# A change to a kernel

A Trainium2 kernel in raw Bass. Each change is traced through the code before it is run; then its result is given, and at the end why.

## The inputs

From the reference program:

~~~python
D_MODEL = 1024
BATCH = 1
SEQ = 256
DEPTH = 2
N_META = 16
GRID_W = 64
NORM_EPS = 1e-6
SC_WIDTH = D_MODEL // 2
SC_KERNEL = 3
GLA_HEADS = 4
GLA_DV = (D_MODEL // 2) // GLA_HEADS
GLA_DK = GLA_DV // 2
GLA_GATE_RANK = 16
GLA_GATE_TAU = 16.0
GLA_CHUNK = 64
MIX_SPLIT_SIZES = [SC_WIDTH] * 3 + [GLA_HEADS * GLA_DK] * 2 + [GLA_HEADS * GLA_DV] * 2 + [GLA_GATE_RANK] * 2
MIX_IN = sum(MIX_SPLIT_SIZES)
ATT_HEAD_DIM = 64
ATT_HEADS = D_MODEL // ATT_HEAD_DIM
ATT_KV_HEADS = 4
ATT_GROUP = ATT_HEADS // ATT_KV_HEADS
ATT_BLOCK = 128
ROPE_THETA = 10000.0
ATT_IN = ATT_HEADS * ATT_HEAD_DIM + 2 * ATT_KV_HEADS * ATT_HEAD_DIM
MOE_GROUPS = 4
MOE_EXPERTS_PER_GROUP = 8
N_EXPERTS = MOE_GROUPS * MOE_EXPERTS_PER_GROUP
MOE_TOP_K = 2
MOE_D_FF = 256
N_EVEN = (DEPTH + 1) // 2
N_ODD = DEPTH // 2
kernel_name = "hybrid_conv_gla_axialgqa_hmoe_encoder"
_drawn_inputs = setup_inputs
def setup_inputs(seed: int = 0) -> dict:
    key = jax.random.key(seed)
    ks = jax.random.split(key, 24)
    nrm = lambda k, shape, scale: jax.random.normal(k, shape, jnp.float32) * scale
    gain = lambda k, shape: 1.0 + 0.02 * jax.random.normal(k, shape, jnp.float32)
    D = D_MODEL
    return {
        "x": nrm(ks[0], (BATCH, SEQ, D), 1.0),
        "meta_tokens": nrm(ks[1], (N_META, D), 1.0),
        "norm_mix": gain(ks[2], (DEPTH, D)),
        "norm_ffn": gain(ks[3], (DEPTH, D)),
        "norm_final": gain(ks[4], (D,)),
        "sc_w_in": nrm(ks[5], (N_EVEN, D, MIX_IN), D ** -0.5),
        "sc_conv_w": nrm(ks[6], (N_EVEN, SC_KERNEL, SC_WIDTH), SC_KERNEL ** -0.5),
        "gla_w_gate_fwd": nrm(ks[7], (N_EVEN, GLA_GATE_RANK, GLA_HEADS * GLA_DK), GLA_GATE_RANK ** -0.5),
        "gla_b_gate_fwd": nrm(ks[8], (N_EVEN, GLA_HEADS * GLA_DK), 0.1),
        "gla_w_gate_bwd": nrm(ks[9], (N_EVEN, GLA_GATE_RANK, GLA_HEADS * GLA_DK), GLA_GATE_RANK ** -0.5),
        "gla_b_gate_bwd": nrm(ks[10], (N_EVEN, GLA_HEADS * GLA_DK), 0.1),
        "gla_norm_w": gain(ks[11], (N_EVEN, GLA_DV)),
        "sc_w_out": nrm(ks[12], (N_EVEN, SC_WIDTH + GLA_HEADS * GLA_DV, D), (SC_WIDTH + GLA_HEADS * GLA_DV) ** -0.5),
        "att_w_in": nrm(ks[13], (N_ODD, D, ATT_IN), D ** -0.5),
        "att_q_norm": gain(ks[14], (N_ODD, ATT_HEAD_DIM)),
        "att_k_norm": gain(ks[15], (N_ODD, ATT_HEAD_DIM)),
        "att_w_out": nrm(ks[16], (N_ODD, ATT_HEADS * ATT_HEAD_DIM, D), (ATT_HEADS * ATT_HEAD_DIM) ** -0.5),
        "moe_w_group": nrm(ks[17], (DEPTH, D, MOE_GROUPS), D ** -0.5),
        "moe_b_group": nrm(ks[18], (DEPTH, MOE_GROUPS), 0.01),
        "moe_w_expert": nrm(ks[19], (DEPTH, D, N_EXPERTS), D ** -0.5),
        "moe_b_expert": nrm(ks[20], (DEPTH, N_EXPERTS), 0.01),
        "moe_w_gate": nrm(ks[21], (DEPTH, N_EXPERTS, D, MOE_D_FF), D ** -0.5),
        "moe_w_up": nrm(ks[22], (DEPTH, N_EXPERTS, D, MOE_D_FF), D ** -0.5),
        "moe_w_down": nrm(ks[23], (DEPTH, N_EXPERTS, MOE_D_FF, D), MOE_D_FF ** -0.5),
    }
def setup_inputs(seed=0):
    import zlib
    import numpy as np
    out = dict(_drawn_inputs(seed))
    spreads = {}
    factors = {'norm_final': 2.876,
     'att_q_norm': 5.905,
     'att_k_norm': 8.0,
     'moe_b_group': 3.386,
     'moe_b_expert': 4.371}
    for name, (base, spread) in spreads.items():
        noise = np.random.default_rng([zlib.crc32(name.encode()), seed]).standard_normal(out[name].shape)
        drawn = base * np.exp(spread * noise) if base else spread * noise
        out[name] = __import__('jax').numpy.asarray(drawn.astype(out[name].dtype))
    for name, factor in factors.items():
        out[name] = (out[name] * factor).astype(out[name].dtype)
    return out
~~~

## The kernel

This version passes the check below. Parts that the changes do not touch are left out, as marked.

~~~python
import concourse.bass as bass
from concourse import mybir
from contextlib import ExitStack
def build_program(nc: bass.Bass, A: dict, out: bass.AP):
    f32 = mybir.dt.float32
    f32r = mybir.dt.float32r
    u32 = mybir.dt.uint32
    i32 = mybir.dt.int32
    ALU = mybir.AluOpType
    ACT = mybir.ActivationFunctionType
    X = mybir.AxisListType.X
    P = 128
    SEQ, D = A["x"].shape[1], A["x"].shape[2]
    NM = A["meta_tokens"].shape[0]
    T = NM + SEQ
    KC = D // P
    TILE_AT = [0, NM, NM + P]
    TILE_N = [NM, P, P]
# ... lines 19 to 21 left out
    G, EPG, F = 4, 8, 256
# ... lines 23 to 25 left out
    NORM_TILES = [[0, 1, 2], [0, 1, 2], [0, 1, 2], [1, 2], [1, 2]]
# ... lines 27 to 29 left out
    NMIX = [len(MIX0_COLS) + 2, len(MIX1_COLS) + 2]
    UNIT = 2048
    RING = 16
    MIX_RING = 8
    MIX_BUFS = 3
    SCRATCH = 15872
    NQ = G * EPG // 4
    SLOTS = 32
    ROUNDS = -(-T // SLOTS)
# ... lines 39 to 51 left out
    with ctx:
        def sb(name, shape, dt=f32):
            return ctx.enter_context(nc.sbuf_tensor(name, shape, dt))
        made = {}
        def sem(name):
            if name not in made:
                made[name] = ctx.enter_context(nc.semaphore(name))
            return made[name]
# ... lines 60 to 62 left out
        with ExitStack() as plain:
            ring = plain.enter_context(nc.sbuf_tensor("ring", [P, RING * UNIT], f32))
            hnT = plain.enter_context(nc.sbuf_tensor("hnT", [P, KC, T], f32))
# ... lines 66 to 113 left out
        ident = consts[:, 0:128]
# ... lines 115 to 119 left out
        before = consts[:, 640:768]
# ... lines 121 to 187 left out
        B = [ctx.enter_context(nc.psum_tensor(f"bank{i}", [P, W], f32)) for i in range(8)]
# ... lines 189 to 196 left out
        def upto(n):
            return sum(len(t) for t in NORM_TILES[:n])
        HN_BEFORE = [0, 3, 6, 6, 8]
        def hnT_count(n):
            return sum(len(t) * (1 if i % 2 else 2) for i, t in enumerate(NORM_TILES[:n]) if i != 2)
        MIX_READ = [[("k", 3), ("v", 3), ("r", 3), ("ax", 4), ("ac", 4), ("ab", 4), ("out0", 3), ("out0", 6)],
                    [("kv", 3), ("q1", 2), ("q2", 2), ("out1", 2), ("out1", 4)]]
        PROJ, total = {}, 0
        for kind, count in (("g", 1), ("q", 2), ("k", 3), ("v", 3), ("r", 3), ("ax", 4), ("ac", 4), ("ab", 4),
                            ("out0", 6), ("kv", 3), ("q1", 2), ("q2", 2), ("out1", 4)):
            PROJ[kind] = total
# ... lines 208 to 214 stand in the diff
            n = mix_unit(l, 0, 0) + u
            mine = n in MIX_POOL
            return ("mix_lo_pool" if mine else "mix_lo_dve"), sum((i in MIX_POOL) == mine for i in range(n + 1))
        def low_mix(eng, ops, l, u):
            n = mix_unit(l, 0, 0) + u
            slot = u % MIX_RING
            eng.wait_ge(sem("mix_hi"), n + 1)
            ops.tensor_tensor(mix_lo[slot][:, :], slots[slot], mix_buf(u)[:, :].bitcast(f32), ALU.subtract)\
               .then_inc(sem(mix_low_done(l, u)[0]), 1)
        def wait_mix_read(eng, l, b):
            kind, count = MIX_READ[l][b]
            eng.wait_ge(sem("proj_ps"), PROJ[kind] + count)
# ... lines 227 to 233 stand in the diff
            sp.dma_start(h[:, 2, :], A["x"][0, P:2 * P, :]).then_inc(sem("h_in"), 16)
            sp.dma_start(h[0:NM, 0, :], A["meta_tokens"]).then_inc(sem("h_in"), 16)
            sp.dma_start(gain[:, :], A["norm_mix"][0:1, :].broadcast_to([P, D])).then_inc(sem("gain0_in"), 16)
# ... lines 237 to 248 left out
            def unit(l, i):
                kind, e, half = UNITS[i]
                dst = slots[RING_ORDER[l][i % RING]]
                if kind == "gu":
                    gu = dst.rearrange("p (u c n) -> p u c n", u=2, c=4)
                    for u, name in enumerate(("moe_w_gate", "moe_w_up")):
# ... lines 255 to 259 left out
            def first_units0():
# ... lines 261 to 271 left out
                for i in range(4, 8):
                    if i % 2 == 0:
                        wait_mix_read(sp, 0, NMIX[0] - 2 + (i - 4) // 2)
                    unit(0, i)
            def first_units1():
# ... lines 277 to 284 left out
                    unit(1, i)
                for i in range(12, 16):
                    if i % 2 == 0:
# ... lines 288 to 294 stand in the diff
                for half in range(2):
                    mix_block(0, b, half)
            def rest_of_units(l):
# ... lines 298 to 302 left out
                more = sp.value_load(more_rounds[0:1, l:l + 1], min_val=0, max_val=ROUNDS - 1)
                with sp.If(more > 0):
                    with sp.Fori(0, more) as r:
# ... lines 306 to 311 left out
                return more
            first_units0()
            more0 = rest_of_units(0)
            for b in range(NMIX[1]):
# ... lines 316 to 323 left out
            for i in range(2):
                sp.wait_ge(sem("hn_ready"), HN_BEFORE[4] + i + 1)
# ... lines 326 to 328 left out
        def _(pool):
# ... lines 330 to 337 left out
            pool.dma_start(wgate[2 * RANK:2 * RANK + 1, 0:256], A["gla_b_gate_fwd"]).then_inc(sem("gla_params_in"), 16)
            pool.dma_start(wgate[2 * RANK:2 * RANK + 1, 256:512], A["gla_b_gate_bwd"]).then_inc(sem("gla_params_in"), 16)
            pool.dma_start(gla_gain[:, :], A["gla_norm_w"].broadcast_to([P, DV])).then_inc(sem("gla_params_in"), 16)
# ... lines 341 to 347 stand in the diff
                low_mix(pool, nc.gpsimd, 0, u)
                if u == 12:
                    low_mix(pool, nc.gpsimd, 0, 13)
# ... lines 351 to 360 left out
            for n in (1, 3, 4):
                src = {1: A["norm_ffn"][0:1, :], 3: A["norm_ffn"][1:2, :], 4: A["norm_final"].rearrange("(a n) -> a n", a=1)}[n]
                pool.wait_ge(sem("hn_ready"), HN_BEFORE[n])
                pool.dma_start(gain[:, :], src.broadcast_to([P, D])).then_inc(sem("gain_in"), 16)
                if n == 3:
                    low_mix(pool, nc.gpsimd, 1, 0)
                    low_mix(pool, nc.gpsimd, 1, 1)
                    pool.memset(pTm[:, :, :], 0.0).then_inc(sem("pool_step"), 1)
                    pool.memset(vm[:, :, :].rearrange("p a b -> p (a b)"), 0.0).then_inc(sem("pool_step"), 1)
                    low_mix(pool, nc.gpsimd, 1, 2)
                    pool.wait_ge(sem("kv_raw"), 3)
                    pool.dma_start(vm[32:32 + NM, 1, :], vm[0:NM, 0, :]).then_inc(sem("vm_in"), 16)
        def wait_h(eng, n, i, steps):
            tiles = len(NORM_TILES[n - 1]) if n else 3
# ... lines 375 to 378 left out
            else:
                eng.wait_ge(sem(f"h_added{n // 2 - 1}"), steps * NQ * 2 * tiles + (NQ - 1) * 2 * tiles + tiles + i + 1)
        def wait_hnT(eng, n):
            eng.wait_ge(sem("hnT_act"), hnT_count(n + 1))
            eng.wait_ge(sem("hnT_dve"), hnT_count(n + 1))
        @block.scalar
        def _(act):
            link = chain(act, "act_chain")
            def norm(n, steps=None):
                tiles = NORM_TILES[n]
                act.wait_ge(sem("clear"), 1)
                link(nc.scalar.activation(junk[:, 0:3], stats[:, n, 1, :], ACT.Sqrt))
                def root(i):
                    t = tiles[i]
                    m = TILE_N[t]
                    act.wait_ge(sem("norm_var"), upto(n) + i + 1)
                    nc.scalar.activation(stats[0:m, n, 2, t:t + 1], stats[0:m, n, 1, t:t + 1], ACT.Sqrt).then_inc(sem("norm_std"), 1)
# ... lines 396 to 403 stand in the diff
                    nc.scalar.activation(hn[0:m, t, :], h[0:m, t, :], ACT.Square,
# ... lines 405 to 418 stand in the diff
                    if i >= 1:
                        root(i - 1)
                root(len(tiles) - 1)
            def transposes_out(n):
                for i, t in enumerate(NORM_TILES[n]):
                    m = TILE_N[t]
                    for half in range(2):
                        act.wait_ge(sem("hnT_ps"), 2 * (HN_BEFORE[n] + i) + half + 1)
                        nc.scalar.activation(hnT_hi[:, 4 * half:4 * half + 4, TILE_AT[t]:TILE_AT[t] + m],
                                             B[half][:, :].rearrange("p (c n) -> p c n", c=4)[:, :, 0:m], ACT.Copy).then_inc(sem("hnT_act"), 1)
            def round_mix(l, b, half):
                u = 2 * b + half
                at = [x % MIX_RING for x in range(2 * NMIX[0])] if l else []
                at += [x % MIX_RING for x in range(u + 1)]
                act.wait_ge(sem(f"mix_w{at[-1]}"), 16 * at.count(at[-1]))
                if u >= MIX_BUFS:
                    b0, half0 = (u - MIX_BUFS) // 2, (u - MIX_BUFS) % 2
                    if half0 == 0:
                        act.wait_ge(sem("mix_used"), l * NMIX[0] + b0 + 1)
                    else:
# ... lines 439 to 446 stand in the diff
            act.wait_ge(sem("proj_ps"), PROJ["g"] + 1)
            nc.scalar.activation(gT[0:2 * RANK, :], B[2][0:2 * RANK, 0:T], ACT.Copy).then_inc(sem("g_ev"), 1)
            for m in range(2):
                act.wait_ge(sem("proj_ps"), PROJ["q"] + m + 1)
                nc.scalar.activation(qT[:, m, :], B[3 + m][:, 0:T], ACT.Copy, scale=DK ** -0.5).then_inc(sem("q_ev"), 1)
# ... lines 452 to 463 left out
            for t in range(3):
# ... lines 465 to 468 left out
                nc.scalar.activation(v[0:n, t, :], B[3 + t][0:n, :], ACT.Copy).then_inc(sem("v_ev"), 1)
            round_mix(0, 3, 0)
            for m in range(2):
                act.wait_ge(sem("kT_ps"), m + 1)
                nc.scalar.activation(kT[:, m, :], B[6 + m][:, 0:T], ACT.Copy).then_inc(sem("kT_ev"), 1)
# ... lines 474 to 480 left out
            for m in range(4):
# ... lines 482 to 485 left out
                nc.scalar.activation(z[:, m, 1:T + 1], B[6 + m % 2][:, 0:T], ACT.Copy).then_inc(sem("ax_ev"), 1)
# ... lines 487 to 500 left out
            nc.scalar.activation(hnT_hi[:, 0:4, :], ya[:, :, :], ACT.Copy).then_inc(sem("feat_hi"), 1)
# ... lines 502 to 513 left out
            def ybT_high(i, t):
                n = TILE_N[t]
                act.wait_ge(sem("ybT_ps"), i + 1)
                nc.scalar.activation(hnT_hi[:, 4:8, TILE_AT[t]:TILE_AT[t] + n],
                                     B[OUT_BANK[i]][:, :].rearrange("p (c n) -> p c n", c=4)[:, :, 0:n], ACT.Copy).then_inc(sem("feat_hi"), 1)
# ... lines 519 to 526 left out
            def moe(l):
                n = 1 + 2 * l
                norm(n)
                tiles = NORM_TILES[n]
                a, b = tiles[0], tiles[-1] + 1
                act.wait_ge(sem("logitsT_ps"), l + 1)
                nc.scalar.activation(logitsT[64:100, TILE_AT[a]:T], B[6][64:100, TILE_AT[a]:T], ACT.Copy).then_inc(sem("logitsT2"), 1)
# ... lines 534 to 537 left out
                def x_out(base, p):
                    for k in (0, 2):
                        act.wait_ge(sem(f"x_ps{l}"), 2 * base + 4 * p + k + 1)
                        nc.scalar.activation(xT[:, 2 * k:2 * k + 2, :], B[0][:, :].rearrange("p (c n) -> p c n", c=2), ACT.Copy).then_inc(sem(f"x_act{l}"), 1)
                def one_round(base):
                    x_out(base, 0)
                    for q in range(NQ):
                        act.wait_ge(sem(f"stage_done{l}"), 3 * base + 3 * q + 2)
                        nc.scalar.activation(act_g, B[2][:, 0:F], ACT.Silu).then_inc(sem(f"silu{l}"), 1)
                        act.wait_ge(sem(f"heT_ps{l}"), base + q + 1)
                        nc.scalar.activation(heT[:, :, :], B[3][:, 0:2 * P].rearrange("p (c n) -> p c n", c=2), ACT.Copy).then_inc(sem(f"heT{l}"), 1)
                        if q % 2 and q + 1 < NQ:
                            x_out(base, q // 2 + 1)
                        act.wait_ge(sem(f"stage_done{l}"), 3 * base + 3 * q + 3)
                        nc.scalar.activation(y[:, 0, :], B[5][:, :], ACT.Copy).then_inc(sem(f"y_act{l}"), 1)
                one_round(0)
                act.wait_ge(sem("rounds_known"), l + 1)
                more = act.value_load(more_rounds[0:1, l:l + 1], min_val=0, max_val=ROUNDS - 1)
# ... lines 556 to 577 left out
            def q_squares(n, i):
# ... lines 579 to 583 left out
                at = 16 + 16 * n + 8 * i
                head_root(4 + 2 * n + i, at, at + 8)
            def k_squares(nth, t):
# ... lines 587 to 591 left out
                if t:
                    nc.scalar.activation(vs[:, t, :], bank[:, 256:512], ACT.Copy, scale=stats[:, 2, 3, t:t + 1]).then_inc(sem("kv_raw"), 1)
                else:
                    act.wait_ge(sem("pool_step"), 5)
                    nc.scalar.activation(vm[0:n, 0, :], bank[0:n, 256:512], ACT.Copy, scale=stats[0:n, 2, 3, 0:1]).then_inc(sem("kv_raw"), 1)
# ... lines 597 to 600 left out
            nc.scalar.activation(parts, B[4][:, :], ACT.Copy).then_inc(sem("parts"), 1)
# ... lines 602 to 613 left out
            nc.scalar.activation(kT1[:, 0:2, NM:T], B[2][:, :].rearrange("p (a n) -> p a n", a=2), ACT.Copy).then_inc(sem("kT1_ev"), 1)
            act.wait_ge(sem("kT_ps"), 2 + 3)
            nc.scalar.activation(kT1[:, :, 0:NM], B[5][:, 0:KVH * NM].rearrange("p (a n) -> p a n", a=KVH), ACT.Copy).then_inc(sem("kT1_ev"), 1)
            def qT_out(n):
                act.wait_ge(sem("qT_ps"), 2 * n + 1)
                nc.scalar.activation(qT1[:, 4 * n:4 * n + 4, 0:P], B[[0, 4][n]][:, :].rearrange("p (c n) -> p c n", c=4), ACT.Copy).then_inc(sem("qT_act"), 1)
            qT_out(0)
            def exps(p):
                for i in range(2):
                    for o in range(2):
                        at = 16 + 16 * (p // 4) + 8 * i + 2 * (p % 4) + o
# ... lines 625 to 629 left out
                        nc.scalar.activation(probs[:, 4 * (p % 2) + 2 * i + o, :], B[2 * i + o][:, 0:T], ACT.Exp,
                                             bias=att_max[:, k:k + 1], scale=hstat[:, 3, at:at + 1],
                                             accum_out=att_sum[:, k:k + 1]).then_inc(sem("p_exp"), 1)
            def pT_out(p):
                if p >= 2:
                    act.wait_ge(sem("oT_ps"), p - 1)
                for o in range(2):
                    act.wait_ge(sem("pT_ps"), 3 * p + o + 1)
                    nc.scalar.activation(pT[:, 2 * (p % 2) + o, :], B[4 + o][:, :], ACT.Copy).then_inc(sem("pT_ev"), 1)
            def oT_high(p):
                act.wait_ge(sem("oT_ps"), p + 1)
                nc.scalar.activation(hnT_hi[:, p, 0:2 * P], B[7][:, 0:2 * P], ACT.Copy).then_inc(sem("feat_hi"), 1)
# ... lines 642 to 658 left out
        def _(dve):
            link = chain(dve, "dve_chain")
            def mean_square(n, i):
                t = NORM_TILES[n][i]
                m = TILE_N[t]
# ... lines 664 to 674 stand in the diff
                    dve.wait_ge(sem("gain0_in"), 16)
                nc.vector.scalar_tensor_tensor(hn[0:m, t, :], h[0:m, t, :], stats[0:m, n, 3, t:t + 1], gain[0:m, :],
                                               ALU.mult, ALU.mult).then_inc(sem("hn_ready"), 1)
            def norm_tile(n, i):
                mean_square(n, i)
                scale_tile(n, i)
            def norm(n):
                tiles = len(NORM_TILES[n])
                mean_square(n, 0)
                for i in range(tiles):
                    if i + 1 < tiles:
                        mean_square(n, i + 1)
                    scale_tile(n, i)
            def transposes_out(n):
                for i, t in enumerate(NORM_TILES[n]):
                    m = TILE_N[t]
                    for half in range(2):
                        part = slice(4 * half, 4 * half + 4)
                        dve.wait_ge(sem("hnT_act"), hnT_count(n) + 2 * i + half + 1)
                        nc.vector.tensor_tensor(hnT_lo[:, part, TILE_AT[t]:TILE_AT[t] + m],
                                                B[half][:, :].rearrange("p (c n) -> p c n", c=4)[:, :, 0:m],
                                                hnT_hi[:, part, TILE_AT[t]:TILE_AT[t] + m].bitcast(f32), ALU.subtract).then_inc(sem("hnT_dve"), 1)
            def turned(n, i):
# ... lines 698 to 705 stand in the diff
            norm(0)
            dve.wait_ge(sem("w_g_in"), 16)
# ... lines 708 to 713 stand in the diff
                if t == 2:
                    low_mix(dve, nc.vector, 0, 3)
                dve.wait_ge(sem("proj_ps"), PROJ["k"] + t + 1)
                nc.vector.tensor_copy(ktok[0:n, t, :], B[5 + t][0:n, 0:256]).then_inc(sem("k_ev"), 1)
# ... lines 718 to 722 left out
            low_mix(dve, nc.vector, 0, 5)
            dve.wait_ge(sem("gla_params_in"), 128)
            for t in range(3):
                n = TILE_N[t]
                if t == 2:
                    low_mix(dve, nc.vector, 0, 7)
# ... lines 729 to 731 left out
            low_mix(dve, nc.vector, 0, 9)
# ... lines 733 to 748 left out
            for m in range(4):
                if m == 3:
                    low_mix(dve, nc.vector, 0, 11)
# ... lines 752 to 805 left out
            def ybT_low(i, t):
                n = TILE_N[t]
                dve.wait_ge(sem("feat_hi"), 1 + i + 1)
                at = slice(TILE_AT[t], TILE_AT[t] + n)
                nc.vector.tensor_tensor(hnT_lo[:, 4:8, at], B[OUT_BANK[i]][:, :].rearrange("p (c n) -> p c n", c=4)[:, :, 0:n],
                                        hnT_hi[:, 4:8, at].bitcast(f32), ALU.subtract).then_inc(sem("ybT_ev"), 1)
# ... lines 812 to 821 left out
            nc.vector.tensor_tensor(fold[:, :], ident[:, 0:36], ident[:, 64:100], ALU.add).then_inc(sem("w_route"), 1)
# ... lines 823 to 826 left out
            for half in range(2):
                for t in range(3):
                    n = TILE_N[t]
                    k = 3 * half + t
                    if k == 2:
                        low_mix(dve, nc.vector, 0, 15)
# ... lines 833 to 837 left out
            def moe(l):
                n = 1 + 2 * l
                tiles = NORM_TILES[n]
# ... lines 841 to 854 stand in the diff
                    last = nc.vector.scalar_tensor_tensor(logits[:, t, :], B[4][:, 36 * t:36 * t + 36], stats[:, n, 3, t:t + 1], b_route[:, l, :], ALU.mult, ALU.add)
                link(last)
                link(nc.vector.tensor_copy(padded[:, a:b, 0:G], logits[:, a:b, 0:G]))
                for t in tiles:
                    last = nc.vector.max(top_g[:, t, :], padded[:, t, :])
                link(last)
                nc.vector.tensor_tensor(expg[:, a:b, :], logits[:, a:b, 0:G], top_g[:, a:b, 0:1].to_broadcast([P, NT, G]),
                                        ALU.subtract).then_inc(sem("gl_shift"), 1)
                for t in tiles:
# ... lines 864 to 867 left out
                link(nc.vector.tensor_tensor(onehot[:, a:b, :], iota[:, 0:G].unsqueeze(1).to_broadcast([P, NT, G]),
                                             gidx.unsqueeze(2).to_broadcast([P, NT, G]), ALU.is_equal))
                link(nc.vector.tensor_scalar(onehot[:, a:b, :], onehot[:, a:b, :], -1.0, 1.0e30, ALU.add, ALU.mult))
                link(nc.vector.tensor_tensor(esel[:, a:b, :, :], logits[:, a:b, G:36].rearrange("p t (g e) -> p t g e", g=G),
                                             onehot[:, a:b, :].unsqueeze(3).to_broadcast([P, NT, G, EPG]), ALU.add))
                flat = esel[:, :, :, :].rearrange("p t g e -> p t (g e)")
                for t in tiles:
                    last = nc.vector.max(top_e[:, t, :], flat[:, t, :])
                link(last)
                for t in tiles:
# ... lines 878 to 880 left out
                iota32 = iota[:, 0:G * EPG].unsqueeze(1).to_broadcast([P, NT, G * EPG])
                for k, dst in ((0, pick0), (1, pick1)):
                    last = nc.vector.tensor_tensor(dst[:, a:b, :], iota32, rstat[:, 1 + k, a:b].unsqueeze(2).to_broadcast([P, NT, G * EPG]), ALU.is_equal)
                link(last)
# ... lines 885 to 890 stand in the diff
                                                    ALU.add, ALU.mult))
                slot_no = iota[:, 1:SLOTS + 1].unsqueeze(1).unsqueeze(1).to_broadcast([P, NT, 8, SLOTS])
                def select(p):
                    nc.vector.tensor_tensor(sel[:, a:b, :, :], slot_no, key[:, a:b, 8 * p:8 * p + 8].unsqueeze(3).to_broadcast([P, NT, 8, SLOTS]),
                                            ALU.is_equal).then_inc(sem(f"sel{l}"), 1)
                def weigh(pairs, p):
                    dve.wait_ge(sem(f"sel{l}"), pairs + p + 1)
                    nc.vector.tensor_tensor(selg[:, a:b, :, :], sel[:, a:b, :, :], gates[:, a:b, 8 * p:8 * p + 8].unsqueeze(3).to_broadcast([P, NT, 8, SLOTS]),
# ... lines 899 to 913 left out
                for k, dst in ((0, pick0), (1, pick1)):
                    last = nc.vector.tensor_tensor(dst[:, a:b, :], dst[:, a:b, :], rstat[:, 6 + k, a:b].unsqueeze(2).to_broadcast([P, NT, G * EPG]), ALU.mult)
                link(last)
                link(nc.vector.tensor_tensor(gates[:, a:b, :], pick0[:, a:b, :], pick1[:, a:b, :], ALU.add))
                if l == 0:
                    link(nc.vector.tensor_tensor(sum4[:, :], ident[:, 0:NM], ident[:, 32:32 + NM], ALU.add))
                    for j in (2, 3):
                        last = nc.vector.tensor_tensor(sum4[:, :], sum4[:, :], ident[:, 32 * j:32 * j + NM], ALU.add)
                        link(last) if j == 2 else last.then_inc(sem("w_route"), 1)
                nadd = 2 * NT
# ... lines 924 to 934 left out
                def one_round(base, pairs):
                    x_out(base, 0)
                    weigh(pairs, 0)
                    dve.wait_ge(sem(f"selg{l}"), pairs + 1)
                    select(1)
                    for q in range(NQ):
                        dve.wait_ge(sem(f"silu{l}"), base + q + 1)
                        nc.vector.tensor_tensor(he, act_g, B[2][:, F:2 * F], ALU.mult).then_inc(sem(f"he{l}"), 1)
                        if q:
                            add_tokens(base, q - 1)
                        if q % 2 and q + 1 < NQ:
                            x_out(base, q // 2 + 1)
                        dve.wait_ge(sem(f"selgT_ps{l}"), base + q + 1)
                        nc.vector.tensor_copy(selgT[:, TILE_AT[a]:T], B[4][:, TILE_AT[a]:T]).then_inc(sem(f"selgT{l}"), 1)
                        if q % 2 and q + 1 < NQ:
                            weigh(pairs, q // 2 + 1)
                            if q + 3 < NQ:
                                dve.wait_ge(sem(f"selg{l}"), pairs + q // 2 + 2)
                                select(q // 2 + 2)
                        dve.wait_ge(sem(f"stage_done{l}"), 3 * base + 3 * q + 3)
                        nc.vector.tensor_copy(y[:, 1, :], B[6][:, :]).then_inc(sem(f"y_dve{l}"), 1)
                    add_tokens(base, NQ - 1)
                one_round(0, 0)
                dve.wait_ge(sem("rounds_known"), l + 1)
                more = dve.value_load(more_rounds[0:1, l:l + 1], min_val=0, max_val=ROUNDS - 1)
                with dve.If(more > 0):
                    with dve.Fori(0, more) as r:
                        dve.wait_ge(sem(f"sel{l}"), (r + 1) * (NQ // 2))
# ... lines 963 to 993 left out
            def head_stats(sq, first, nth, t):
                n = TILE_N[t]
                at = slice(first, first + sq.shape[1])
                link(nc.vector.tensor_reduce(hstat[0:n, 0, at], sq[0:n], X, ALU.add))
                nc.vector.tensor_scalar(hstat[0:n, 1, at], hstat[0:n, 0, at], 1.0 / HD, eps_var[0:n, t:t + 1], ALU.mult, ALU.add).then_inc(sem("head_var"), 1)
# ... lines 999 to 1023 left out
            def query_scale(n):
                at = slice(16 + 16 * n, 32 + 16 * n)
# ... lines 1026 to 1048 left out
            def maxima(p):
                for i in range(2):
# ... lines 1051 to 1055 left out
                    at = 16 + 16 * (p // 4) + 8 * i + 2 * (p % 4)
                    k = 4 * p + 2 * i
                    nc.vector.tensor_tensor(att_max[:, k:k + 2], att_rcp[:, k:k + 2], hstat[:, 3, at:at + 2], ALU.mult).then_inc(sem("s_max"), 1)
# ... lines 1059 to 1106 left out
        def _(pe):
            mm = nc.tensor.matmul
            def transposes(n):
                for i, t in enumerate(NORM_TILES[n]):
                    m = TILE_N[t]
                    pe.wait_ge(sem("hn_ready"), HN_BEFORE[n] + i + 1)
                    if i == 0:
                        pe.wait_ge(sem("ident_in"), 16)
                    for half in range(2):
                        if i and n % 2:
                            pe.wait_ge(sem(f"hnT_{('act', 'dve')[half]}"), hnT_count(n) + i)
                        elif i:
                            pe.wait_ge(sem("hnT_dve"), hnT_count(n) + 2 * i - 1 + half)
                        for c in range(4):
                            last = nc.tensor.transpose(B[half][:, c * P:c * P + m], hn[0:m, t, 4 * half + c:D:KC], ident[0:m, 0:m])
                        last.then_inc(sem("hnT_ps"), 1)
# ... lines 1123 to 1155 left out
            def token_major(w, t, lo, hi, bank, rows=None, closing=False, at=None):
                n = rows or TILE_N[t]
                at = TILE_AT[t] if at is None else at
# ... lines 1159 to 1166 left out
            for t in range(3):
                n = TILE_N[t]
                mm(B[t][0:n, :], gT[:, TILE_AT[t]:TILE_AT[t] + n], wgate[:, :], start=True, stop=True).then_inc(sem("la_ps"), 1)
# ... lines 1170 to 1224 left out
            def scores(i, t):
                n = TILE_N[t]
                at = TILE_AT[t]
# ... lines 1228 to 1234 left out
            def outputs(i, t):
                n = TILE_N[t]
                at = TILE_AT[t]
# ... lines 1238 to 1249 left out
                for hd in range(HEADS):
# ... lines 1251 to 1253 left out
                    for j, (tt, p0, cn) in enumerate(CHUNKS):
                        if tt != t:
                            continue
                        for d, prev in ((0, j - 1), (1, 3 - j)):
                            if 0 <= prev <= 3:
                                last = mm(o[p0:p0 + cn, m * DV:(m + 1) * DV], E[rows, 2 * d + m, at + p0:at + p0 + cn],
                                          state[rows, 4 * d + prev, m, :], start=False, stop=True, skip_group_check=True)
                last.then_inc(sem("o_ps"), 1)
            def yb_transposes(i, t):
                n = TILE_N[t]
                pe.wait_ge(sem("yb_ready"), 4 * i + 4)
                for hd in range(HEADS):
                    last = nc.tensor.transpose(B[OUT_BANK[i]][:, hd * P:hd * P + n], yb[0:n, t, hd * P:(hd + 1) * P], ident[0:n, 0:n])
# ... lines 1267 to 1289 left out
            def moe(l):
                n = 1 + 2 * l
                tiles = NORM_TILES[n]
                a, b = tiles[0], tiles[-1] + 1
                NT = b - a
                NT = b - a
                def turn(i):
# ... lines 1297 to 1308 stand in the diff
                    at = slice(TILE_AT[t], TILE_AT[t] + TILE_N[t])
                    pe.wait_ge(sem("hnT_act"), hnT_count(n) + i + 1)
                    pe.wait_ge(sem("hnT_dve"), hnT_count(n) + i + 1)
                    for c in range(0, KC, 2):
# ... lines 1313 to 1325 stand in the diff
                    cols = slice(TILE_AT[t], TILE_AT[t] + P)
                    last = mm(B[4][:, 36 * t:36 * t + 36], logitsT[0:100, cols], fold[0:100, :], start=True, stop=True)
                last.then_inc(sem("logits_ps"), 1)
                pe.wait_ge(sem("chosen"), l + 1)
                for t in tiles:
# ... lines 1331 to 1334 left out
                for s in tiles:
# ... lines 1336 to 1338 left out
                nadd = 2 * NT
# ... lines 1340 to 1343 left out
                def gate_up(r, q, halves=(0, 1)):
                    for half in halves:
                        if q % 2 == 0:
                            pe.wait_ge(sem(f"x_act{l}"), r * NQ + q + half + 1)
                            pe.wait_ge(sem(f"x_dve{l}"), r * NQ + q + half + 1)
                        w = [unit.rearrange("p (u c n) -> p u c n", u=2, c=4) for unit in arrived(r, 3 * q + half)]
                        for cc in range(4):
                            c = 4 * half + cc
                            for j in range(4):
                                at = slice(SLOTS * j, SLOTS * j + SLOTS)
                                mine = slice(q % 2 * P + SLOTS * j, q % 2 * P + SLOTS * j + SLOTS)
                                last = mm(B[2][at, :], xT[:, c, mine], w[j][:, :, cc, :], start=(c == 0), stop=(c == KC - 1))
                        last.then_inc(sem(f"stage_done{l}"), 1)
                def he_transposes(r, q):
                    pe.wait_ge(sem(f"he{l}"), r * NQ + q + 1)
                    for c in range(2):
                        last = nc.tensor.transpose(B[3][:, c * P:(c + 1) * P], he[:, c:F:2], ident)
                    last.then_inc(sem(f"heT_ps{l}"), 1)
                def down(r, q):
                    pe.wait_ge(sem(f"heT{l}"), r * NQ + q + 1)
                    w = arrived(r, 3 * q + 2)
                    for half in range(2):
                        for c in range(2):
                            for j in range(4):
                                at = slice(SLOTS * j, SLOTS * j + SLOTS)
                                last = mm(B[5 + half][at, :], heT[:, c, at], w[j][:, c * D + half * W:c * D + half * W + W], start=(c == 0), stop=(c == 1))
                    last.then_inc(sem(f"stage_done{l}"), 1)
                def gather(r, p, banks=(0, 1, 2, 3)):
                    pe.wait_ge(sem(f"sel{l}"), r * (NQ // 2) + p + 1)
                    for k in banks:
                        if k >= 2:
                            pe.wait_ge(sem(f"x_{('act', 'dve')[k % 2]}{l}"), r * NQ + 2 * p + 1)
                        for cc in range(2):
                            c = 2 * k + cc
                            for t in tiles:
                                picks = sel[:, t, :, :].rearrange("p j s -> p (j s)")
                                last = mm(B[k % 2][:, 2 * P * cc:2 * P * cc + 2 * P], hn[:, t, c:D:KC], picks, start=(t == a), stop=(t == b - 1))
                        last.then_inc(sem(f"x_ps{l}"), 1)
                def transpose_weights(r, q):
                    pe.wait_ge(sem(f"selg{l}"), r * (NQ // 2) + q // 2 + 1)
                    if q:
                        pe.wait_ge(sem(f"h_added{l}"), (r * NQ + q) * nadd)
                    for t in tiles[::-1]:
                        m = TILE_N[t]
                        last = nc.tensor.transpose(B[4][:, TILE_AT[t]:TILE_AT[t] + m], selg[0:m, t, q % 2 * 4:q % 2 * 4 + 4, :].rearrange("p j s -> p (j s)"), ident[0:m, 0:m])
                    last.then_inc(sem(f"selgT_ps{l}"), 1)
                def scatter(r, q):
                    pe.wait_ge(sem(f"selgT{l}"), r * NQ + q + 1)
                    for k in range(nadd):
                        half, t = k // NT, tiles[k % NT]
                        m = TILE_N[t]
                        if k == 0:
                            pe.wait_ge(sem(f"y_act{l}"), r * NQ + q + 1)
                        if k == NT:
                            pe.wait_ge(sem(f"y_dve{l}"), r * NQ + q + 1)
# ... lines 1399 to 1429 stand in the diff
            for c in range(KC):
                nc.tensor.transpose(B[c // 2][:, 2 * P * (c % 2):2 * P * (c % 2) + P], h[:, 1, c:D:KC], ident)
            for c in range(KC):
                nc.tensor.transpose(B[6][:, NM * c:NM * c + NM], h[0:NM, 0, c:D:KC], ident[0:NM, 0:NM])
            wait_h(pe, 2, 2, steps)
            for c in range(KC):
                last = nc.tensor.transpose(B[c // 2][:, 2 * P * (c % 2) + P:2 * P * (c % 2) + 2 * P], h[:, 2, c:D:KC], ident)
# ... lines 1437 to 1439 left out
            for c in range(KC):
                pe.wait_ge(sem("featT_lo"), c + 1)
                for t in (1, 2):
                    last = split_product(B[[5, 7][t - 1]][:, :], features(c, TILE_AT[t], TILE_AT[t] + P), w(c, 0, W), c == 0, c == KC - 1)
# ... lines 1444 to 1462 left out
            for x in range(2):
                for hv in (2 * x, 2 * x + 1):
                    for t in (1, 2):
                        last = nc.tensor.transpose(B[2 + x][:, 2 * P * (hv % 2) + P * (t - 1):2 * P * (hv % 2) + P * t], ks2[:, t, hv, :], ident)
# ... lines 1467 to 1574 left out
~~~

## The check

Each version is built for the chip and then run in the instruction-level simulator with its race detector on. The run must end, and the outputs must be finite and agree with the reference within bounds. A version can fail by a data race, a semaphore race, a deadlock, NaN or inf, wrong values, a read of memory that it has not written, or a refusal by the build. The simulator fills memory that was never written with NaN and refuses most reads of bytes that still belong to an earlier tile.

## Change 1, to the kernel above

~~~diff
--- before.py
+++ after.py
@@ -208,7 +208,7 @@
             total += count
         def mix_unit(l, b, half):
             return 2 * (l * NMIX[0] + b) + half
-        MIX_POOL = [mix_unit(0, 0, 0) + u for u in range(2 * NMIX[0]) if u % 2 == 0 or u == 13] + [mix_unit(1, 0, 0) + u for u in range(3)]
+        MIX_POOL = [mix_unit(0, 0, 0) + u for u in range(2 * NMIX[0]) if u % 2 == 0 and u or u == 13] + [mix_unit(1, 0, 0) + u for u in range(3)]
         def mix_buf(u):
             return mix_hi[2 - u % MIX_BUFS]
         def mix_low_done(l, u):
@@ -227,7 +227,10 @@
         def score_place(i, hd):
             return B[2 + hd][:, 0:2 * P] if i < 2 else B[2 + hd % 2][:, 2 * P * (hd // 2):2 * P * (hd // 2) + 2 * P]
         OUT_BANK = [6, 0, 4]
-        TURN_BANK = [[(0, 1), (2, 3), (0, 1)], [(4, 5), (0, 1)]]
+        TURN_BANK = [[(4, 5), (2, 3), (0, 1)], [(4, 5), (0, 1)]]
+        def turn_place(n, i, half):
+            m = TILE_N[NORM_TILES[n][i]]
+            return B[TURN_BANK[n // 2][i][half]][:, 0:4 * m].rearrange("p (c n) -> p c n", c=4)
         @block.sync
         def _(sp):
             sp.dma_start(h[:, 1, :], A["x"][0, 0:P, :]).then_inc(sem("h_in"), 16)
@@ -288,7 +291,7 @@
                         wait_mix_read(sp, 1, NMIX[1] - 2 + (i - 12) // 2)
                     unit(1, i)
             for b in range(NMIX[0]):
-                if b == 1:
+                if b == 2:
                     sp.dma_start(consts[:, P:], A["consts"][:, P:]).then_inc(sem("consts_in"), 16)
                 if 2 * b >= MIX_RING:
                     wait_mix_read(sp, 0, b - MIX_RING // 2)
@@ -341,7 +344,7 @@
             with nc.allow_non_contiguous_dma("1536 single elements, once"):
                 for t in range(3):
                     pool.dma_start(conv_w[:, t, :], A["sc_conv_w"][0, t, :].rearrange("(c p) -> p c", p=P)).then_inc(sem("gla_params_in"), 16)
-            for u in range(0, 2 * NMIX[0], 2):
+            for u in range(2, 2 * NMIX[0], 2):
                 if u == 2 * NMIX[0] - 4:
                     pool.wait_ge(sem("feat_hi"), 1)
                     nc.gpsimd.tensor_tensor(hnT_lo[:, 0:4, :], ya[:, :, :], hnT_hi[:, 0:4, :].bitcast(f32), ALU.subtract).then_inc(sem("pool_step"), 1)
@@ -396,8 +399,7 @@
                 def turned(i, t):
                     m = TILE_N[t]
                     act.wait_ge(sem("hnT_ps"), 2 * (HN_BEFORE[n] + i) + 1)
-                    nc.scalar.activation(hnT[:, 0:4, TILE_AT[t]:TILE_AT[t] + m],
-                                         B[TURN_BANK[n // 2][i][0]][:, :].rearrange("p (c n) -> p c n", c=4)[:, :, 0:m], ACT.Copy).then_inc(sem("hnT_act"), 1)
+                    nc.scalar.activation(hnT[:, 0:4, TILE_AT[t]:TILE_AT[t] + m], turn_place(n, i, 0), ACT.Copy).then_inc(sem("hnT_act"), 1)
                 def squares(i, t):
                     wait_h(act, n, i, steps)
                     m = TILE_N[t]
@@ -405,14 +407,17 @@
                                          accum_out=stats[0:m, n, 0, t:t + 1]).then_inc(sem("norm_ss"), 1)
                 if n % 2:
                     last = len(tiles) - 1
-                    for i, t in enumerate(tiles):
-                        squares(i, t)
-                        if i == last:
-                            turned(last - 1, tiles[last - 1])
-                            turned(last, t)
+                    for i in range(last):
+                        squares(i, tiles[i])
                         root(i)
-                        if i < last - 1:
-                            turned(i, t)
+                    for i in range(last):
+                        turned(i, tiles[i])
+                        if i == 0 and last == 2:
+                            squares(last, tiles[last])
+                    turned(last, tiles[last])
+                    if last == 1:
+                        squares(last, tiles[last])
+                    root(last)
                     return
                 for i, t in enumerate(tiles):
                     squares(i, t)
@@ -439,8 +444,8 @@
                         wait_mix_read(act, l, b0)
                 nc.scalar.activation(mix_buf(u)[:, :], slots[at[-1]], ACT.Copy).then_inc(sem("mix_hi"), 1)
             norm(0)
+            transposes_out(0)
             round_mix(0, 0, 0)
-            transposes_out(0)
             round_mix(0, 0, 1)
             round_mix(0, 1, 0)
             act.wait_ge(sem("pool_step"), 2)
@@ -664,11 +669,16 @@
                 dve.wait_ge(sem("norm_ss"), upto(n) + i + 1)
                 nc.vector.tensor_scalar(stats[0:m, n, 1, t:t + 1], stats[0:m, n, 0, t:t + 1], 1.0 / D, EPS, ALU.mult, ALU.add)\
                   .then_inc(sem("norm_var"), 1)
-            def scale_tile(n, i):
+            def invert_root(n, i):
                 t = NORM_TILES[n][i]
                 m = TILE_N[t]
                 dve.wait_ge(sem("norm_std"), upto(n) + i + 1)
                 link(nc.vector.reciprocal(stats[0:m, n, 3, t:t + 1], stats[0:m, n, 2, t:t + 1]))
+            def scale_tile(n, i, inverted=False):
+                t = NORM_TILES[n][i]
+                m = TILE_N[t]
+                if not inverted:
+                    invert_root(n, i)
                 if i == 0 and n:
                     dve.wait_ge(sem("gain_in"), {1: 16, 3: 32, 4: 48}[n])
                 elif i == 0:
@@ -698,8 +708,7 @@
                 t = NORM_TILES[n][i]
                 m = TILE_N[t]
                 dve.wait_ge(sem("hnT_ps"), 2 * (HN_BEFORE[n] + i) + 2)
-                nc.vector.tensor_copy(hnT[:, 4:8, TILE_AT[t]:TILE_AT[t] + m],
-                                      B[TURN_BANK[n // 2][i][1]][:, :].rearrange("p (c n) -> p c n", c=4)[:, :, 0:m]).then_inc(sem("hnT_dve"), 1)
+                nc.vector.tensor_copy(hnT[:, 4:8, TILE_AT[t]:TILE_AT[t] + m], turn_place(n, i, 1)).then_inc(sem("hnT_dve"), 1)
             link(nc.vector.memset(hn[:, 0, :], 0.0))
             nc.vector.memset(stats[:, :, :, :].rearrange("p a b c -> p (a b c)"), 1.0).then_inc(sem("clear"), 1)
             nc.vector.memset(z[:, :, :].rearrange("p a b -> p (a b)"), 0.0).then_inc(sem("clear"), 1)
@@ -708,6 +717,7 @@
             link(nc.vector.tensor_copy(w_g_hi[:, :, :], w_g_in))
             nc.vector.tensor_tensor(w_g_lo[:, :, :], w_g_in, w_g_hi[:, :, :].bitcast(f32), ALU.subtract).then_inc(sem("clear"), 1)
             transposes_out(0)
+            low_mix(dve, nc.vector, 0, 0)
             low_mix(dve, nc.vector, 0, 1)
             for t in range(3):
                 n = TILE_N[t]
@@ -841,14 +851,13 @@
                 a, b = tiles[0], tiles[-1] + 1
                 NT = b - a
                 nc.vector.memset(logitsT[32:64, :], 0.0).then_inc(sem("logitsT_clear"), 1)
-                for i in range(NT - 1):
+                for i in range(NT):
                     turned(n, i)
-                mean_square(n, NT - 1)
-                turned(n, NT - 1)
-                scale_tile(n, NT - 1)
                 dve.wait_ge(sem("logitsT_ps"), l + 1)
                 dve.wait_ge(sem("logitsT_clear"), l + 1)
                 nc.vector.tensor_copy(logitsT[0:36, TILE_AT[a]:T], B[6][0:36, TILE_AT[a]:T]).then_inc(sem("logitsT"), 1)
+                mean_square(n, NT - 1)
+                invert_root(n, NT - 1)
                 link(nc.vector.memset(padded[:, :, :].rearrange("p a b -> p (a b)"), -3.0e38))
                 dve.wait_ge(sem("logits_ps"), l + 1)
                 for t in tiles:
@@ -885,6 +894,7 @@
                 nc.vector.tensor_tensor(chosen[:, a:b, :], pick0[:, a:b, :], pick1[:, a:b, :], ALU.add).then_inc(sem("chosen"), 1)
                 nc.vector.tensor_tensor(rstat[:, 3, a:b].unsqueeze(2), top_e[:, a:b, 1:2], top_e[:, a:b, 0:1],
                                         ALU.subtract).then_inc(sem("top_diff"), 1)
+                scale_tile(n, NT - 1, inverted=True)
                 dve.wait_ge(sem("chosen"), l + 1)
                 dve.wait_ge(sem("rank_ps"), l + 1)
                 link(nc.vector.scalar_tensor_tensor(key[:, a:b, :], B[7][:, 0:96].rearrange("p (t e) -> p t e", t=3)[:, a:b, :], 1.0, chosen[:, a:b, :],
@@ -1297,12 +1307,9 @@
                     t = tiles[i]
                     m = TILE_N[t]
                     wait_h(pe, n, i, None)
-                    if i == 2:
-                        pe.wait_ge(sem("hnT_act"), hnT_count(n) + 1)
-                        pe.wait_ge(sem("hnT_dve"), hnT_count(n) + 1)
                     for half in range(2):
                         for c in range(4):
-                            last = nc.tensor.transpose(B[TURN_BANK[l][i][half]][:, c * P:c * P + m], h[0:m, t, 4 * half + c:D:KC], ident[0:m, 0:m])
+                            last = nc.tensor.transpose(turn_place(n, i, half)[:, c, :], h[0:m, t, 4 * half + c:D:KC], ident[0:m, 0:m])
                         last.then_inc(sem("hnT_ps"), 1)
                 def route(i):
                     t = tiles[i]
@@ -1313,13 +1320,12 @@
                         mm(B[6][0:36, at], w_route[l][:, c, :], hnT[:, c, at], start=(c == 0), stop=(c == KC - 2))
                         last = mm(B[6][64:100, at], w_route[l][:, c + 1, :], hnT[:, c + 1, at], start=(c == 0), stop=(c == KC - 2))
                     return last
-                for i in range(NT - 1):
+                for i in range(NT):
                     turn(i)
                 pe.wait_ge(sem("w_route"), 3)
-                for i in range(NT - 1):
-                    route(i)
-                turn(NT - 1)
-                route(NT - 1).then_inc(sem("logitsT_ps"), 1)
+                for i in range(NT):
+                    last = route(i)
+                last.then_inc(sem("logitsT_ps"), 1)
                 pe.wait_ge(sem("logitsT"), l + 1)
                 pe.wait_ge(sem("logitsT2"), l + 1)
                 for t in tiles:
@@ -1399,31 +1405,37 @@
                         if k >= 2:
                             pe.wait_ge(sem(f"h_added{l}"), (r * NQ + q) * nadd + k - 1)
                         mm(B[[7, 4][k % 2]][0:m, :], selgT[:, TILE_AT[t]:TILE_AT[t] + m], y[:, half, :], start=True, stop=True).then_inc(sem(f"sc_ps{l}"), 1)
-                def one_round(r):
+                def all_but_last(r):
                     gather(r, 0, (0, 1))
                     gate_up(r, 0, (0,))
                     gather(r, 0, (2, 3))
                     gate_up(r, 0, (1,))
-                    for q in range(NQ):
+                    for q in range(NQ - 1):
                         if q:
                             gate_up(r, q)
-                        if 0 < q < NQ - 1:
                             scatter(r, q - 1)
                         he_transposes(r, q)
-                        if q % 2 and q + 1 < NQ:
+                        if q % 2:
                             gather(r, q // 2 + 1)
-                        if q == NQ - 1:
-                            scatter(r, q - 1)
                         transpose_weights(r, q)
                         down(r, q)
-                    scatter(r, NQ - 1)
-                one_round(0)
+                def last_quad(r):
+                    q = NQ - 1
+                    gate_up(r, q)
+                    he_transposes(r, q)
+                    scatter(r, q - 1)
+                    transpose_weights(r, q)
+                    down(r, q)
+                    scatter(r, q)
+                all_but_last(0)
                 pe.wait_ge(sem("rounds_known"), l + 1)
                 more = pe.value_load(more_rounds[0:1, l:l + 1], min_val=0, max_val=ROUNDS - 1)
                 with pe.If(more > 0):
                     with pe.Fori(0, more) as r:
+                        last_quad(r)
                         pe.wait_ge(sem(f"h_added{l}"), (r + 1) * NQ * nadd)
-                        one_round(r + 1)
+                        all_but_last(r + 1)
+                last_quad(more)
                 return more
             steps = moe(0)
             wait_h(pe, 2, 1, steps)
~~~

### Trace

1. Hunks in order.
 - `MIX_POOL` drops unit 0.
 - `TURN_BANK[0][0]` goes from (0,1) to (4,5); `turn_place` packs 4*m columns.
 - The rest of consts loads at b == 2.
 - Pool's `low_mix` loop starts at 2.
 - Activation `turned` reads `turn_place`, and the odd-n norm order changes.
 - `transposes_out(0)` precedes `round_mix(0,0,0)`.
 - Vector: `invert_root` split out, `turned` through `turn_place`, `low_mix` of unit 0 added, last tile's mean and root after the logitsT copy, its scaling after `top_diff`.
 - PE: `turn` loses the i == 2 wait, all turns precede all routes, `one_round` splits into `all_but_last` and `last_quad`.

2. Unit 0. `u % 2 == 0 and u or u == 13` gives 0 for u=0, so it is left out; 2, 4, ... and 13 stay. `mix_low_done(0,0)` becomes ("mix_lo_dve", 1), unit 1 gives 2, unit 2 gives ("mix_lo_pool", 1). Vector issues units 0 then 1, and Pool starts at 2, so each increment matches its count. Unit 0 waits mix_hi >= 1, which comes from `round_mix(0,0,0)` after activation's `transposes_out(0)`. That needs PE transposes and Vector copies, neither of which needs unit 0.

3. Does unit 8 on Pool overwrite `mix_lo[0]` written by Vector before it is read? Pool waits mix_hi >= 9. Activation's unit 8 needs the second load into slot 0, and sync issues it only after `wait_mix_read(sp, 0, 0)`. That proj_ps value means PE finished block 0, which used the low part. Likewise `round_mix` of unit 3 waits mix_used >= 1 before rewriting buffer 2. Ordered through those waits.

4. Consts at b == 2: no mix-read wait stands ahead of it, since 2*2 < 8. It is delayed only by the issue of block 1. PE waits on consts_in, whose count is unchanged, and Vector's uses come behind PE increments issued after that wait.

5. `turn_place`. For n=1, i=0, m=16: columns 0:64 viewed as (4,16). PE writes `[:, c, :]` = columns 16c..16c+16, and both readers take the same view. For m=128 it is the whole 512-column bank. n//2 is 0 for n=1 and 1 for n=3, matching the old `l`. The output shape is [128,16] and the input shape [16,128] from h[0:16], a legal fp32 transpose.

6. Removed wait in `turn(2)`. It protected banks 0,1 against tile 0's readers. Tile 0 is now in 4,5, tile 1 in 2,3, tile 2 in 0,1. For l=1 they are (4,5),(0,1). No pair is reused, so nothing needs that wait. B[4] is rewritten by the logits products only after logitsT, which follows route(0) and its waits on hnT_act and hnT_dve; the readers are done.

7. Are banks 4,5 free when tile 0 is turned in layer 0? `wait_h(pe, 1, 0)` covers tile 0's additions; products for tiles 1 and 2 of the second half (k=4, k=5) may still be pending. The old code wrote 0,1 there and 2,3 after tile 1, so k=4 is not in 0,1 and k=5 is not in 0 to 3. Whether either sits in 4 or 5 lies in lines left out (the out0 products and their additions). `OUT_BANK[2]` = 4 is read by `ybT_low`, which precedes the output additions on Vector. This place stays open.

8. Activation order, n=1 (last=2): squares0, root0, squares1, root1, turned0, squares2, turned1, turned2, root2. norm_ss, norm_std and hnT_act increments remain in tile order. n=3 (last=1): squares0, root0, turned0, turned1, squares1, root1. root(last) waits norm_var from Vector's `mean_square`, now after the logitsT copy. That copy waits logitsT_ps, which needs route(last), which needs hnT_act from turned(last), issued before root(last). No cycle. Afterwards activation waits logitsT_ps, already on its way, and writes logitsT2.

9. PE: turn(0..NT-1) waits only for h, whose additions Vector finishes before `turned`. Route i waits counts + i + 1, all produced without a route. `last.then_inc(logitsT_ps)` is once per layer, as before. B[6] accumulates per tile with disjoint columns; each tile's group closes before the next opens, in both row halves.

10. Vector: `invert_root` is linked before the logits line reads `stats[:, n, 3, t]`, so the last tile's reciprocal is present. Does the late `scale_tile` leave hn stale for `gather`? It precedes the linked `key` op and `select(0)` on Vector, and ScalarE/VectorE queues are strict FIFO in the Trainium skill's PSUM page. PE waits sel before gathering; the linked ops behind the scaling wait out completion in between. Activation's junk squares into hn[last] are complete by norm_std, which invert_root has waited for.

11. Gain: Pool reloads for n=3 at hn_ready >= 6, reached only after the last tile of n=1 is scaled, and for n=4 at 8. The late scaling cannot meet a new gain. Scaling waits on nothing from rank, so a possible PE wait on hn_ready before rank would still be met.

12. PE rounds, NQ=8. Old q=7: gate_up, he_transposes, scatter(6), transpose_weights, down, scatter(7); `last_quad` is the same. q=1..6: gate_up, scatter(q-1), he_transposes, gather at q=1,3,5, transpose_weights, down; same. With more=0: all_but_last(0), last_quad(0). With more=2: rounds 0,0',1,1',2,2' follow the old order, with the h_added wait (r+1)*8*nadd after last_quad(r). `last_quad(more)` uses a register value in waits, as `wait_h(..., steps)` already does. `arrived` is left out; at four units per call a round takes 96, and 96 % 16 = 0, so slots would not depend on the round.

13. PE now waits rounds_known before quad 7. Could its producer need quad 7? Activation's round and Vector's printed round body contain no such increment, and both wait on it right after round 0. The producer itself is in lines left out; the printed flow places routing results before the rounds.

14. Weighing. Counts, order and wait chains close on the printed lines. The riskiest new access is the transpose of tile 0 into banks 4,5 during layer 0, guarded by `wait_h(pe, n, i, None)`; only the unseen bank choice of k=4, k=5 could make it a race. The printed lines show no fault, so the forecast is a pass with that reservation.

Verdict before the run: it passes the check (chance of passing: 75 in 100).

### Result

The version passed the check. It also gave the right result on a Trainium2 chip.

## Why change 1 passed

A near version failed with a data race:

~~~text
PsumBankConflict: PSUM bank conflict (core 0): Activation READ(bank4) and the earlier DVE READ(bank4) both use PSUM bank 4, partitions 0-31, and nothing orders them: the earlier instruction is DVE instruction #156 and engine Activation is only synchronized with DVE instructions through #151.
Prior Instruction I-2249 : DVE TensorCopy wait:S[hnT_ps]>=8 out=[dt.float32@hnT_set+1088:[[2176, 128], [272, 4], [1, 16]]] in=[dt.float32@bank4_set+64:[[512, 128], [1, 64]]]  update:S[hnT_dve]++1
[cut]
~~~

From that version to this one:

~~~diff
--- before.py
+++ after.py
@@ -228,9 +228,8 @@
             return B[2 + hd][:, 0:2 * P] if i < 2 else B[2 + hd % 2][:, 2 * P * (hd // 2):2 * P * (hd // 2) + 2 * P]
         OUT_BANK = [6, 0, 4]
-        TURN_BANK = [[(4, 4), (2, 3), (0, 1)], [(4, 5), (0, 1)]]
+        TURN_BANK = [[(4, 5), (2, 3), (0, 1)], [(4, 5), (0, 1)]]
         def turn_place(n, i, half):
             m = TILE_N[NORM_TILES[n][i]]
-            at = 4 * m * half if m < P else 0
-            return B[TURN_BANK[n // 2][i][half]][:, at:at + 4 * m].rearrange("p (c n) -> p c n", c=4)
+            return B[TURN_BANK[n // 2][i][half]][:, 0:4 * m].rearrange("p (c n) -> p c n", c=4)
         @block.sync
         def _(sp):
@@ -400,5 +399,5 @@
                 def turned(i, t):
                     m = TILE_N[t]
-                    act.wait_ge(sem("hnT_ps"), 2 * (HN_BEFORE[n] + i) + (1 if t else 2))
+                    act.wait_ge(sem("hnT_ps"), 2 * (HN_BEFORE[n] + i) + 1)
                     nc.scalar.activation(hnT[:, 0:4, TILE_AT[t]:TILE_AT[t] + m], turn_place(n, i, 0), ACT.Copy).then_inc(sem("hnT_act"), 1)
                 def squares(i, t):
~~~

The place most easily broken is tile 0's turn in layer 0. `turn_place` packs it into 4*16 = 64 columns per half, and Activation and Vector copy the two halves with nothing ordering them. `TURN_BANK = [[(4, 5), (2, 3), (0, 1)], ...` keeps them apart: Activation reads bank 4 after `hnT_ps` >= 7, while PE may still write half 1 to bank 5, and Vector reads bank 5 after 8.

The near version had `(4, 4)` and `at = 4 * m * half`, so both halves shared bank 4 at columns 0:64 and 64:128. Its Activation wait of 2*(3+0)+2 = 8 kept that read behind PE's second write, but released both readers on the same count. The message shows Vector's TensorCopy with `wait:S[hnT_ps]>=8` reading `bank4_set+64`. The Activation read is likely `turned(0, 0)`; its instruction is not named.

The deciding rule is in the message and the Trainium skill's PSUM page: two engines may not access one bank × 32-partition quadrant together, two reads and disjoint columns included. By that page the near version would also risk a collision error and wrong data on silicon; no chip run of it is shown. Across tiles the pairs (4,5), (2,3), (0,1) are disjoint, which makes the removed `i == 2` wait unnecessary.

The trace in hindsight. The forecast was right. Steps 5 and 6 decided it: the packed view agrees for writer and readers, and no bank pair is reused between tiles. They never state that Activation and Vector need separate banks within tile 0, which is the risk the near version met; the banks 4,5 that step 6 gives tile 0 are what closes it. Step 7's open doubt, whether k=4 or k=5 still occupies bank 4 or 5, rested on left-out lines; the simulator pass finds no conflict there, and the chip run gave the right result. Steps 10 and 13 rested in part on left-out lines (`select(0)`, the producer of `rounds_known`), as did step 12's remark on `arrived`; the run ended with agreeing outputs.

To carry over. When a change packs small PSUM outputs or moves them to other banks, check for each pair of engines that read them whether they share a bank and quadrant with no order between them, since disjoint columns and read-only access do not make that safe.
